# A change to a kernel

A Trainium2 kernel in Tile. Each change is traced through the code before it is run; then its result is given, and at the end why.

## The inputs

From the reference program:

~~~python
D_MODEL = 1024
BATCH = 1
SEQ = 2048
DEPTH = 1
CTX_LEN = 256
GRID_W = 64
D_INNER = 2 * D_MODEL
W_POOL = D_INNER // 2
W_SSD = D_INNER - W_POOL
POOL_WINDOWS = (2, 4, 8, 16)
N_POOL_GROUPS = len(POOL_WINDOWS)
POOL_GROUP_W = W_POOL // N_POOL_GROUPS
SSD_HEADDIM = 64
SSD_HEADS = W_SSD // SSD_HEADDIM
SSD_GROUPS = 4
SSD_HEADS_PER_GROUP = SSD_HEADS // SSD_GROUPS
D_STATE = 128
D_CONV = 4
CONV_LEFT = D_CONV // 2
CHUNK = 128
N_DIR = 2
GN = SSD_GROUPS * D_STATE
CONV_DIM = W_SSD + 2 * GN
OFF_POOL_Z = W_POOL
OFF_SSD_Z = 2 * W_POOL
OFF_XBC = 2 * W_POOL + W_SSD
OFF_DT = OFF_XBC + CONV_DIM
PROJ_DIM = OFF_DT + N_DIR * SSD_HEADS
EPS = 1e-6
kernel_name = "hybrid_pool_ssd_prefix_dit_block"
_first_inputs = setup_inputs
_narrow_inputs = setup_inputs
~~~

The reference program's inputs, by name, type and shape:

~~~text
x: float32 [1, 2048, 1024]
c: float32 [1, 1024]
ctx: float32 [1, 256, 1024]
c_ctx: float32 [1024]
norm_w: float32 [1, 1024]
w_ada: float32 [1, 1024, 3072]
b_ada: float32 [1, 3072]
w_in: float32 [1, 1024, 5152]
conv_w: float32 [1, 4, 2048]
conv_b: float32 [1, 2048]
a_log: float32 [1, 2, 16]
dt_bias: float32 [1, 2, 16]
d_skip: float32 [1, 16]
ssd_norm_w: float32 [1, 1024]
pool_w: float32 [1, 4, 256, 256]
pool_scale: float32 [1, 1024]
w_out: float32 [1, 2048, 1024]
final_norm_w: float32 [1024]
~~~

## The kernel

This version passes the check below. Parts that the changes do not touch are left out, as marked.

~~~python
from contextlib import ExitStack
import concourse.bass as bass
import concourse.tile as tile
from concourse import mybir
from concourse.masks import make_identity
from concourse._compat import with_exitstack
F32 = mybir.dt.float32
F32R = mybir.dt.float32r
AF = mybir.ActivationFunctionType
ALU = mybir.AluOpType
PSUM = bass.MemoryType.PSUM
DRAM = bass.MemoryType.DRAM
EPS = 1e-6
T = 2048
NCH = 16
NC2 = 18
WINDOWS = (2, 4, 8, 16)
@with_exitstack
def hybrid_block(ctx, tc, d, out):
    nc = tc.nc
    P = 128
    cpool = ctx.enter_context(tc.tile_pool(name="cpool", bufs=1))
    hmp = ctx.enter_context(tc.tile_pool(name="hmp", bufs=4))
    psum = ctx.enter_context(tc.tile_pool(name="psum", bufs=4, space=PSUM))
    drp = ctx.enter_context(tc.tile_pool(name="drp", bufs=1, space=DRAM))
    def slot(name, shape, dt):
        return hmp.tile(shape, dt, tag="slot", name=name)
    def pp(name):
        return psum.tile([P, 512], F32, tag="pp", name=name)
    def aux(name):
        return psum.tile([P, 512], F32, tag="aux", name=name)
    def const(name, shape, src=None, dt=F32, pool=None):
        t = (pool or cpool).tile(shape, dt, tag=name, bufs=1, name=name)
        if src is not None:
            nc.sync.dma_start(t, src)
        return t
    def dram(name, shape):
        return drp.tile(shape, F32, tag=name, name=name)
    def mm(o, l, r, start, stop):
        nc.tensor.matmul(o, l, r, start=start, stop=stop)
    s_xt = dram("s_xt", [NC2 * P, 1024])
# ... lines 42 to 54 left out
    rpool = rstack.enter_context(tc.tile_pool(name="rawp", bufs=2, side="right"))
    wpool = wstack.enter_context(tc.tile_pool(name="wpool", bufs=2, side="right"))
    dstack = ExitStack()
    dp = dstack.enter_context(tc.tile_pool(name="dtp", bufs=1, side="right"))
    cstack = ExitStack()
    cp = cstack.enter_context(tc.tile_pool(name="convp", bufs=3, side="right"))
    start = ExitStack()
    sp = start.enter_context(tc.tile_pool(name="startp", bufs=2))
    ccol = const("ccol", [P, 8, 2], d["ccol"])
    ident = const("ident", [P, P])
    make_identity(nc, ident)
    ones = sp.tile([P, P], F32, tag="ones", bufs=1, name="ones")
# ... lines 67 to 73 left out
    srow = sp.tile([P, 8, 32], F32, tag="srow", bufs=1, name="srow")
    nc.gpsimd.memset(srow, 0.0)
    def exp_table(after):
        with tc.issue_after(after.ins):
            nc.scalar.preload_act_table_set("natural_log_exp_and_others")
    exp_table(nc.scalar.activation(scol, ccol, AF.Silu))
    nc.vector.tensor_copy(srow[:, :, 0:2], scol)
    def rsqrt(pool, ms, n, nm):
        v = pool.tile([P, n], F32, tag="rv", name=f"rv{nm}")
        t = pool.tile([P, 2, n], F32, tag="rt", name=f"rt{nm}")
        *_, r = logrsqrt(pool, ms, v, t, n, nm, nc.vector)
        return r
    def logrsqrt(pool, ms, v, t, n, nm, eng):
        r = pool.tile([P, n], F32, tag="rr", name=f"rr{nm}")
# ... lines 88 to 95 left out
        nc.scalar.activation(r, r, AF.Exp, scale=-0.5)
# ... lines 97 to 103 left out
        eng.tensor_tensor(r, r, v, op=ALU.mult)
        yield r
    def diag(r, n, nm):
        dg = cp.tile([P, 512], F32, tag="cacc", name=f"dg{nm}")[:, 0:n * P]
        for j in range(n):
            nc.scalar.activation(dg[:, j * P:(j + 1) * P], ident, AF.Copy, scale=r[:, j:j + 1])
        return dg
    def ada_rows(ps, wa, k):
        for j in range(4):
            nc.tensor.matmul(ps[32 * j:32 * j + 32, :], srow[:, k, :], wa[:, j * 512:(j + 1) * 512],
                             start=k == 0, stop=k == 7, tile_position=(0, 32 * j), skip_group_check=True)
    class Tokens:
        def __init__(s, h, n, src, who, nm, raw=None, share=6):
            s.share = share
            s.h, s.n, s.src, s.who, s.nm, s.whole = h, n, src, who, nm, raw
        def load(s):
            nc.sync.dma_start(s.whole, s.src)
        def raw(s, k):
            if s.whole is not None:
                return s.whole[:, k, :]
            if k % 2 == 0:
                s.piece = rpool.tile([P, 2, s.n], F32, tag="wraw", name=f"raw_{s.nm}_{k}")
                nc.sync.dma_start(s.piece, s.src[:, k:k + 2, :])
            return s.piece[:, k % 2, :]
        def square(s, k):
            eng, first = (nc.gpsimd, 0) if k < s.share else (nc.vector, s.share)
            start = k == first
            sq = sp.tile([P, s.n], F32, tag=f"sqa{first > 0}" if start else "sq", bufs=1 if start else 2,
                         name=f"sq_{s.nm}_{k}")
            s.last = nc.scalar.activation(sq, s.raw(k), AF.Square, scale=1.0 / 32.0)
            if start:
                s.acc[first] = sq
            else:
                eng.tensor_tensor(s.acc[first], s.acc[first], sq, op=ALU.add)
        def squares(s):
            s.acc = {}
            order = (6, 7, 0, 1, 2, 3, 4, 5) if s.share == 6 else (4, 5, 0, 1, 6, 7, 2, 3)
            for k in order:
                s.square(k)
                yield
            nc.vector.tensor_tensor(s.acc[0], s.acc[0], s.acc[s.share], op=ALU.add)
        def mean(s):
            s.ms = aux(f"ms_{s.nm}")
            nt = s.n // P
            for j in range(nt):
                mm(s.ms[:, j:j + 1], s.acc[0][:, j * P:(j + 1) * P], ones[:, 0:1], True, True)
            v = sp.tile([P, nt], F32, tag="rv", name=f"rv{s.nm}")
            t = sp.tile([P, 2, nt], F32, tag="rt", name=f"rt{s.nm}")
            for r in logrsqrt(sp, s.ms[:, 0:nt], v, t, nt, s.nm, nc.vector if s.nm in ("c", "l0") else nc.gpsimd):
                yield
            s.dg = diag(r, nt, s.nm)
        def spread(s):
            s.pr = aux(f"rstd_{s.nm}")
            mm(s.pr[:, 0:s.n], ones, s.dg, True, True)
        def modulate(s):
            w = slice(s.who, s.who + 1)
            tts = []
            for k in range(10):
                if k < 8:
                    tt = sp.tile([P, s.n], F32, tag="tt", bufs=3, name=f"tt_{s.nm}_{k}")
# ... lines 164 to 171 left out
    def raw_weights(src, nm):
        raw = rpool.tile([P, 8, P], F32, tag="wraw", name=f"wraw_{nm}")
        nc.sync.dma_start(raw, src)
        return raw
    def split_weights(raw, nm, eng=nc.gpsimd):
        w = wpool.tile([P, 2, 8, P], F32R, tag="w", name=f"w_{nm}")
        nc.scalar.copy(w[:, 0], raw)
        eng.tensor_tensor(w[:, 1], raw, w[:, 0].bitcast(F32), op=ALU.subtract)
        return w
    def weights(src, nm):
        return split_weights(raw_weights(src, nm), nm)
    def project(ps, w, hm, between=None):
        for k in range(8):
            if between:
                between()
            mm(ps, w[:, 0, k, :], hm[:, 0, k, :], k == 0, False)
            mm(ps, w[:, 0, k, :], hm[:, 1, k, :], False, False)
            mm(ps, w[:, 1, k, :], hm[:, 0, k, :], False, k == 7)
    def project_dt(hm, n, c0, nm):
        ps = pp(f"pdt_{nm}")
        for k in range(8):
            mm(ps[:, 0:n], wd[:, k, :], hm[:, 0, k, :], k == 0, False)
            mm(ps[:, 0:n], wd[:, k, :], hm[:, 1, k, :], False, k == 7)
        yield
        dtc = sp.tile([64, 512], F32, tag="sq", name=f"dtc_{nm}")
        nc.scalar.copy(dtc[:, 0:n], ps[0:64, 0:n])
        yield
        pt = aux(f"pt_{nm}")
        for i in range(n // P):
            mm(pt[:, i * 32:(i + 1) * 32], dtc[:, i * P:(i + 1) * P], eye2, True, True)
        yield
        nc.vector.tensor_copy(dt_raw[:, c0:c0 + n // P, :].rearrange("p c h -> p (c h)"), pt[:, 0:n // 4])
    def conv_store(acc, u, ct, c0, n):
        if ct < 12:
            nc.vector.transpose(u[:, 0:n], acc)
            dst, col = (s_xt, ct * P) if ct < 8 else (s_bt, (ct - 8) * P)
            dst = dst[c0 * P:c0 * P + n, :].rearrange("(b j) c -> j b c", j=32)
            for a in range(4):
                nc.sync.dma_start(dst[:, :, col + 32 * a:col + 32 * a + 32],
                                  u[32 * a:32 * a + 32, 0:n].rearrange("j (b i) -> j b i", i=32))
        if ct >= 8:
            g, j = (ct - 8) % 4, (ct - 8) // 4
            nc.scalar.dma_start(s_bc[c0:c0 + n // P, g, :, j, :].rearrange("c p t -> p c t"),
                                acc.rearrange("p (c t) -> p c t", t=P))
    def conv(u, n, ct, c0):
        acc = cp.tile([P, 512], F32, tag="cacc", name=f"cacc_{ct}_{c0}")[:, 0:n]
        nc.scalar.activation(acc, u[:, 0:n], AF.Identity, scale=conv_w[:, ct, 0:1], bias=conv_b[:, ct:ct + 1])
        for k in range(1, 4):
            nc.vector.scalar_tensor_tensor(acc, u[:, k:k + n], conv_w[:, ct, k:k + 1], acc,
                                           op0=ALU.mult, op1=ALU.add)
        nc.scalar.activation(acc, acc, AF.Silu)
        conv_store(acc, u, ct, c0, n)
    class Columns:
        def __init__(s, ct):
            s.ct, s.u, s.ready, s.ps = ct, None, [], {}
        def spill(s, ps, c0, n):
            u = cp.tile([P, 516], F32, tag="u", bufs=5, name=f"us{s.ct}_{c0}")[:, 0:n]
            nc.scalar.copy(u, ps[:, 0:n])
            nc.sync.dma_start(s_raw[s.ct, :, c0:c0 + n], u)
        def recall(s, b):
            u = cp.tile([P, 516], F32, tag="u", bufs=5, name=f"ur{s.ct}_{b}")
            n = 256 if b == 4 else 512
            lo, hi = (0 if b in (0, 4) else 2), (0 if b in (3, 4) else 1)
            if not lo:
                nc.gpsimd.memset(u[:, 0:2], 0.0)
            if not hi:
                nc.gpsimd.memset(u[:, n + 2:n + 3], 0.0)
            nc.sync.dma_start(u[:, 2 - lo:n + 2 + hi], s_raw[s.ct, :, 512 * b - lo:512 * b + n + hi])
            conv(u, n, s.ct, 4 * b)
        def context(s):
            s.pc = pp(f"pc{s.ct}")
            project(s.pc[:, 0:256], s.w, hc)
        def context_out(s):
            u = cp.tile([P, 516], F32, tag="u", bufs=5, name=f"uc{s.ct}")
            nc.gpsimd.memset(u[:, 0:2], 0.0)
            nc.gpsimd.memset(u[:, 258:260], 0.0)
            nc.scalar.copy(u[:, 2:258], s.pc[:, 0:256])
            s.ready.append((u, 256, s.ct, 16))
        def block(s, b):
            s.ps[b] = pp(f"px{s.ct}_{b}")
            project(s.ps[b], s.w, hm[b])
        def block_out(s, b):
            u = cp.tile([P, 516], F32, tag="u", bufs=5, name=f"u{s.ct}_{b}")
            nc.scalar.copy(u[:, 2:514], s.ps[b])
            if b == 0:
                nc.gpsimd.memset(u[:, 0:2], 0.0)
            else:
                nc.gpsimd.tensor_copy(u[:, 0:2], s.u[:, 512:514])
                nc.gpsimd.tensor_copy(s.u[:, 514:515], u[:, 2:3])
                s.ready.append((s.u, 512, s.ct, 4 * (b - 1)))
            if b == 3:
                nc.gpsimd.memset(u[:, 514:515], 0.0)
                s.ready.append((u, 512, s.ct, 12))
            s.u = u
        def conv(s):
            while s.ready:
                conv(*s.ready.pop(0))
    hc = dp.tile([P, 2, 8, 256], F32R, tag="hc", name="hc")
    dt_raw = const("dt_raw", [P, NC2, 32], pool=dp)
    wd = sp.tile([P, 8, P], F32R, tag="wd", bufs=1, name="wd")
    ctxt = Tokens(hc, 256, d["ctxT"], 1, "c", wpool.tile([P, 8, 256], F32, tag="w", name="xc"))
# ... lines 273 to 275 left out
    def latent(b, raw=None):
        tok.append(Tokens(None, 512, d["xT"][b], 0, f"l{b}", raw, (4, 4, 6, 6)[b]))
        if raw is not None:
            tok[b].load()
    def latent_slot(b):
        tok[b].h = slot(f"hm{b}", [P, 2, 8, 512], F32R)
        hm.append(tok[b].h)
    xs = slot("xs", [P, 2, 8, 512], F32)
    maps_wl = [cp.tile([P, 516], F32, tag="u", bufs=5, name=f"wl{g}")[:, 0:512].rearrange("p (a b) -> p a b", a=2)
               for g in range(4)]
    def map_input(g):
        src = cu[:, 2048 * g:2048 * g + 2048] if g < 2 else xs[:, 1, 4 * g - 8:4 * g - 4].rearrange("p a b -> p (a b)")
        return src.rearrange("p (a b) -> p a b", a=2)
    def map_result(g):
        return cu[:, 2048 * (g ^ 2):2048 * (g ^ 2) + 2048].rearrange("p (k t) -> p k t", k=8)
    def map_load(g):
        nc.sync.dma_start(maps_wl[g], d["pool_w"][g])
        nc.sync.dma_start(map_input(g), d["w_uT"][g])
    def pool_map(g):
        for k in range(8):
            ps = pp(f"pw{g}_{k}")
            for a in range(2):
                mm(ps[:, 0:256], map_input(g)[:, a, k * P:(k + 1) * P], maps_wl[g][:, a, :], a == 0, a == 1)
            nc.scalar.copy(map_result(g)[:, k, :], ps[:, 0:256])
    def map_store(g):
        for a in range(2):
            nc.sync.dma_start(s_wp[2 * g + a], map_result(g)[:, :, a * P:(a + 1) * P])
    def load_ada(k):
        nc.sync.dma_start(ada[k // 4][:, k % 4, :], d["w_ada"][k * P:(k + 1) * P, 0:2048])
    cols = [Columns(ct) for ct in range(16)]
    map_load(0)
    latent(0, xs[:, 0])
    ctxt.load()
    map_load(1)
    norm_w = const("norm_w", [P, 8], d["norm_w"], pool=dp)
# ... lines 311 to 319 left out
    draw = cp.tile([P, 516], F32, tag="u", bufs=5, name="draw")[:, 0:256].rearrange("p (k h) -> p k h", k=8)
# ... lines 321 to 326 left out
    conv_b = const("conv_b", [P, 16], d["conv_b"], pool=dp)
    dtb_row = const("dtb_row", [P, 32], d["dt_bias"].broadcast_to([P, 32]), pool=dp)
    a_row = const("a_row", [P, 32], d["a_log"].broadcast_to([P, 32]), pool=dp)
    nc.vector.memset(wd.bitcast(F32), 0.0)
    pm = pp("pm")
    pool_map(0)
    squares = tok[0].squares()
    for _ in range(4):
        next(squares)
    def rows(*ks):
        for k in ks:
            ada_rows(pm, ada[k // 4][:, k % 4, :], k)
    for _ in squares:
        pass
    chain = tok[0].mean()
    next(chain)
    for _ in ctxt.squares():
        pass
    for _ in chain:
        pass
    pool_map(1)
    tok[0].spread()
    rows(0, 1)
    for _ in ctxt.mean():
# ... lines 351 to 356 left out
    rows(4, 5)
    ctxt.spread()
    cols[0].w = split_weights(raws[0], "x0")
    rows(6, 7)
    pmc = aux("pmc")
    mrow = sp.tile([P, 512], F32, tag="tt", bufs=3, name="mrow")
    nc.vector.tensor_copy(mrow, pm)
    for i in range(4):
        nc.tensor.transpose(pmc[:, i * P:(i + 1) * P], mrow[:, i * P:(i + 1) * P], ident)
    nc.vector.tensor_tensor(mod.rearrange("p (j i) w -> p j i w", i=4),
                            pmc.rearrange("p (i j w) -> p j i w", i=4, j=4)[:, :, :, 0:2],
                            b_mod.rearrange("p (j i) -> p j i", i=4).unsqueeze(3).broadcast_to([P, 4, 4, 2]),
                            op=ALU.add)
    nc.vector.scalar_tensor_tensor(acol, mod[:, 8:16, :], 1.0,
                                   norm_w.unsqueeze(2).broadcast_to([P, 8, 2]),
                                   op0=ALU.add, op1=ALU.mult)
    cols[1].w = split_weights(raws[1], "x1")
# ... lines 374 to 387 left out
    def ahead(*blocks):
        for b in blocks:
            yield from tok[b].squares()
            yield from tok[b].mean()
            tok[b].spread()
    for b in range(4):
        if b > 0:
# ... lines 395 to 418 left out
    tabs = ctx.enter_context(tc.tile_pool(name="tabs", bufs=1))
# ... lines 420 to 426 left out
    af_t = const("af_t", n4, pool=tabs)
    ee_t = const("ee_t", n4, pool=tabs)
    dec_t = const("dec_t", n4, pool=tabs)
    nrb_t = const("nrb_t", [P, NCH, 16], pool=tabs)
    def dt_tables():
        nc.vector.tensor_tensor(
            dt_t.rearrange("p d c h -> p c d h"), dt_raw.rearrange("p c (d h) -> p c d h", h=16),
            dtb_row.rearrange("p (d h) -> p d h", h=16).unsqueeze(1).broadcast_to([P, NC2, 2, 16]), op=ALU.add)
        u, z, q = ee_t, dec_t, af_t
        nc.vector.scalar_tensor_tensor(u, dt_t, -1.0, dt_t, op0=ALU.mult, op1=ALU.max)
        yield
        nc.scalar.activation(u, u, AF.Exp, scale=-1.0)
        nc.scalar.activation(a_row, a_row, AF.Exp)
        yield
        nc.vector.tensor_scalar(z, u, 2.0, None, op0=ALU.add)
# ... lines 442 to 449 left out
        nc.vector.scalar_tensor_tensor(dt_t, dt_t, 0.0, q, op0=ALU.max, op1=ALU.add)
        adt = ee_t
        nc.vector.tensor_scalar(a_row, a_row, -1.0, None, op0=ALU.mult)
        nc.vector.tensor_tensor(
            adt, dt_t, a_row.rearrange("p (d h) -> p d h", h=16).unsqueeze(2).broadcast_to(n4), op=ALU.mult)
        for s, tri in ((0, triU), (1, triL)):
            ps = aux(f"cum{s}")
            mm(ps[:, 0:288], tri, adt[:, s].rearrange("p c h -> p (c h)"), True, True)
            nc.vector.tensor_copy(af_t[:, s].rearrange("p c h -> p (c h)"), ps[:, 0:288])
        nc.sync.dma_start(s_af, af_t)
        nc.sync.dma_start(dec_t[:, 0], s_af[127:128, 0].broadcast_to([P, NC2, 16]))
        nc.sync.dma_start(dec_t[:, 1], s_af[0:1, 1].broadcast_to([P, NC2, 16]))
        nc.vector.tensor_scalar(nrb_t, af_t[:, 1, 0:NCH, :], -1.0, None, op0=ALU.mult)
        yield
        nc.scalar.activation(ee_t, af_t, AF.Exp)
        nc.scalar.activation(dec_t, dec_t, AF.Exp)
        for s in range(2):
            for a in range(2):
                pt = aux(f"rowt{s}{a}")
                nc.tensor.transpose(
                    pt[:, 0:P], af_t[:, s, 8 * a:8 * a + 8, :].rearrange("p c h -> p (c h)"), ident)
                rt = cp.tile([P, 516], F32, tag="u", bufs=5, name=f"rt{s}{a}")
                rt = rt[:, 0:P]
# ... lines 473 to 475 left out
    gp = gstack.enter_context(tc.tile_pool(name="gatep", bufs=1))
    gacc = gp.tile([P, 1024], F32, tag="gacc", name="gacc")
    def gate_row(k):
        wg = rpool.tile([P, 1024], F32, tag="wraw", name=f"wg{k}")
# ... lines 480 to 484 left out
        if k == 7:
            brow = rpool.tile([1, 1024], F32, tag="wraw", name="brow")
            nc.sync.dma_start(brow, d["b_g"])
            nc.vector.tensor_tensor(gacc[0:1, :], gacc[0:1, :], brow, op=ALU.add)
            for j in range(2):
                gb = aux(f"gb{j}")
                mm(gb, allone, gacc[:, 512 * j:512 * j + 512], True, True)
                nc.scalar.copy(gacc[:, 512 * j:512 * j + 512], gb)
    def prep(k):
        hi, lo = room[:, k % 2, 0, :], room[:, k % 2, 1, :]
        raw = lo.bitcast(F32)
        nc.sync.dma_start(raw, d["w_out"][k * P:(k + 1) * P, :])
        leave()
        nc.vector.scalar_tensor_tensor(raw, raw, rowscale[:, k:k + 1], gacc, op0=ALU.mult, op1=ALU.mult)
        nc.scalar.copy(hi, raw)
        nc.gpsimd.tensor_tensor(lo, raw, hi.bitcast(F32), op=ALU.subtract)
        done.append((s_wo[k], room[:, k % 2]))
    done = []
    def leave():
        for dst, w in done:
            nc.sync.dma_start(dst, w.bitcast(F32))
        done.clear()
# ... lines 507 to 509 left out
    for ct in range(2, 16):
# ... lines 511 to 518 left out
        elif ct == 12:
            room = dp.tile([P, 2, 8, 256], F32R, tag="hc", name="wos")
# ... lines 521 to 536 left out
    tabs2 = ctx.enter_context(tc.tile_pool(name="tabs2", bufs=1))
    dskip = const("dskip", [P, 16], d["d_skip"].broadcast_to([P, 16]), pool=tabs2)
    mcol = const("mcol", [P, 1], pool=tabs2)
    nc.vector.memset(mcol, 1.0 / 256.0)
    hst = const("hst", [P, 4, 256], pool=tabs2)
    def h4(t):
        return t.rearrange("p (h q) -> p h q", q=64)
    def decb(s, c, g):
        return dec_t[:, s, c, 4 * g:4 * g + 4].unsqueeze(2).broadcast_to([P, 4, 64])
    def sweep(bp):
        items = [(c, g) for g in range(4) for c in (16, 17)]
        items += [(c, g) for c in range(NCH - 1, -1, -1) for g in range(4)]
        hb, s0, held = {}, {}, []
        w_t = const("w_t", n4, pool=bp)
        for s, l in ((0, 127), (1, 0)):
            nc.sync.dma_start(w_t[:, s], s_af[l:l + 1, s].broadcast_to([P, NC2, 16]))
        nc.vector.tensor_tensor(w_t, w_t, af_t, op=ALU.subtract)
        yield
        with tc.issue_after(silus[-1].ins):
            nc.scalar.activation(w_t, w_t, AF.Exp)
        nc.vector.tensor_tensor(w_t, w_t, dt_t, op=ALU.mult)
        def fetch(c, g):
            xt = bp.tile([P, 256], F32, tag="xt", bufs=3, name=f"xt{c}_{g}")
            nc.sync.dma_start(xt, s_xt[c * P:c * P + P, 256 * g:256 * g + 256])
            bl = bp.tile([P, P], F32, tag="bl", bufs=3, name=f"bl{c}_{g}")
            nc.sync.dma_start(bl, s_bt[c * P:c * P + P, P * g:P * g + P])
            return xt, bl
        def first(c, g, xt, bl):
            bt = bp.tile([P, 2, P], F32R, tag="bt", name=f"bt{c}_{g}")
            nc.scalar.copy(bt[:, 0], bl)
            nc.vector.tensor_tensor(bt[:, 1], bl, bt[:, 0].bitcast(F32), op=ALU.subtract)
            xw = bp.tile([P, 2, 4, 64], F32, tag="xw", name=f"xw{c}_{g}")
            for s in range(2):
                nc.vector.tensor_tensor(
                    xw[:, s], h4(xt),
                    w_t[:, s, c, 4 * g:4 * g + 4].unsqueeze(2).broadcast_to([P, 4, 64]), op=ALU.mult)
            xw = xw.rearrange("p s h q -> p (s h q)")
            xh = bp.tile([P, 512], F32R, tag="xh", name=f"xh{c}_{g}")
            nc.scalar.copy(xh, xw)
            xr = bp.tile([P, 512], F32R, tag="xr", name=f"xr{c}_{g}")
            nc.gpsimd.tensor_tensor(xr, xw, xh.bitcast(F32), op=ALU.subtract)
            tk = bp.tile([P, 2, 256], F32, tag="tk", bufs=3, name=f"tkw{c}_{g}") if c < NCH else None
            if c < NCH:
                nc.gpsimd.tensor_tensor(h4(tk[:, 0, :]), h4(xt),
                                        dskip[:, 4 * g:4 * g + 4].unsqueeze(2).broadcast_to([P, 4, 64]), op=ALU.mult)
            return tk, bt, xh, xr
        def second(c, g, tk, bt, xh, xr):
            ps = aux(f"st{c}_{g}")
            mm(ps, bt[:, 0], xh, True, False)
            mm(ps, bt[:, 1], xh, False, False)
            mm(ps, bt[:, 0], xr, False, True)
            if c == 16:
                s0[g] = bp.tile([P, 512], F32, tag="xw", name=f"s0_{g}")
                nc.scalar.copy(s0[g], ps)
                return
            if c == 17:
                nc.vector.tensor_tensor(h4(hst[:, g]), h4(s0[g][:, 0:256]), decb(0, 17, g), op=ALU.mult)
                nc.vector.tensor_tensor(hst[:, g], hst[:, g], ps[:, 0:256], op=ALU.add)
                hb[g] = bp.tile([P, 256], F32, tag="hb", bufs=5, name=f"hb_{g}")
                nc.vector.tensor_tensor(h4(hb[g]), h4(ps[:, 256:512]), decb(1, 16, g), op=ALU.mult)
                nc.vector.tensor_tensor(hb[g], hb[g], s0[g][:, 256:512], op=ALU.add)
                return
            nc.scalar.copy(tk[:, 1, :], ps[:, 0:256])
            nc.scalar.dma_start(s_tok[c, g, :, 0:2, :], tk)
            nc.sync.dma_start(s_tok[c, g, :, 2, :], hb[g])
            if c > 0:
                nh = bp.tile([P, 256], F32, tag="hb", bufs=5, name=f"hb{c}_{g}")
# ... lines 604 to 606 left out
        fetched = [fetch(*items[0])]
        for k, it in enumerate(items):
            if k + 1 < len(items):
                fetched.append(fetch(*items[k + 1]))
# ... lines 611 to 616 left out
    def z_product(w, j, b, between=None):
        ps = pp(f"pz{j}_{b}")
        project(ps, w, hm[b], between)
        return ps
    def z_gate(t, ps, j, b):
        silu = nc.scalar.activation(t, ps, AF.Silu)
        nc.scalar.dma_start(s_bc[4 * b:4 * b + 4, j // 2, :, 2 + j % 2, :].rearrange("c p t -> p c t"),
                            t.rearrange("p (c t) -> p c t", t=P))
        return silu
    def z_block(ep, w, j, b, between=None):
        t = ep.tile([P, 512], F32, tag="ev", name=f"z{j}_{b}")
        return z_gate(t, z_product(w, j, b, between), j, b)
    with tc.tile_pool(name="sweepp", bufs=2) as bp, tc.tile_pool(name="evp", bufs=3) as ep:
# ... lines 630 to 632 left out
        def between():
            count[0] += 1
            if count[0] * len_sweep >= len_between * taken[0]:
                taken[0] += 1
                next(sw, None)
        upper = (2, 3)
        for j in range(8):
# ... lines 640 to 644 left out
            for src, dst, fn in ((d["w_zp"][j], s_zp, AF.Silu), (s_wp[j], s_v, AF.Copy)):
                w = weights(src, f"p{j}_{fn}")
                for i, b in enumerate(upper):
                    t = ep.tile([P, 512], F32, tag="ev", name=f"e{j}_{b}_{fn}")
# ... lines 649 to 655 left out
    ep = estack.enter_context(tc.tile_pool(name="evq", bufs=2, side="right"))
    lower = (0, 1)
    order = (6, 7, 4, 5, 2, 3, 0, 1)
    sources = []
    for i, j in enumerate(order):
        if i < 4:
            sources.append((d["w_z"][i], f"z{i}"))
# ... lines 663 to 665 left out
    def following():
        w = ahead.pop(0)
        if sources:
            ahead.append(weights(*sources.pop(0)))
        return w
    def box_pair(xp, j, inv):
        win = WINDOWS[j // 2]
        hw = win // 2
        va = xp.tile([P, 48, 64], F32, tag="va", bufs=2, name=f"va{j}")
        nc.gpsimd.memset(va[:, 0:hw, :], 0.0)
        nc.gpsimd.memset(va[:, 32 + hw:32 + win, :], 0.0)
        vf = va[:, hw:hw + 32, :]
        nc.sync.dma_start(vf[:, 16:32, :].rearrange("p r q -> p (r q)"), s_v[j])
# ... lines 679 to 683 left out
        zt = xp.tile([P, T], F32, tag="zt", name=f"zt{j}")
# ... lines 685 to 690 left out
        bufs = [bx[:, 0:3072], bx[:, 3072:6144]]
        cur = va
        n, step, which = 32 + win, 1, 0
        while step < win:
# ... lines 695 to 697 left out
            else:
                cw = 64 + win
                full = bufs[which][:, 0:32 * cw].rearrange("p (r q) -> p r q", q=cw)
                nc.gpsimd.memset(full[:, :, 0:hw], 0.0)
                nc.gpsimd.memset(full[:, :, 64 + hw:cw], 0.0)
                dst = full[:, :, hw:hw + 64]
                n = 32
# ... lines 705 to 725 left out
    wout = [slot("wout0", [P, 4, 2, 1024], F32R)]
    def prepare(k):
        nc.sync.dma_start(wout[k // 4][:, k % 4].bitcast(F32), s_wo[k])
    with tc.tile_pool(name="boxp", bufs=1) as xp:
        for i, j in enumerate(order):
            if j % 2 == 0:
                inv = bx[:, 6144:8192]
                nc.sync.dma_start(inv, d["inv"][j // 2:j // 2 + 1].broadcast_to([P, T]))
            if i < 4:
                w = following()
# ... lines 736 to 738 left out
            if i >= 4:
                prepare(i - 4)
    class Step:
        def __init__(s, c, g):
            s.c, s.g, s.nm, s.hs = c, g, f"{c}_{g}", slice(4 * g, 4 * g + 4)
        def load(s):
            c, g, nm, hs = s.c, s.g, s.nm, s.hs
            s.bc = lp.tile([P, 4, P], F32, tag="bc", bufs=3, name=f"bc{nm}")
            nc.sync.dma_start(s.bc, s_bc[c, g])
            s.e1 = lp.tile([P, 4, P], F32, tag="e1", name=f"e1{nm}")
            nc.sync.dma_start(s.e1, s_rows[0:1, c, hs, :].broadcast_to([P, 4, P]))
            s.e2 = lp.tile([P, 4, P], F32, tag="e2", name=f"e2{nm}")
            nc.sync.dma_start(s.e2, s_rows[1:2, c, hs, :].broadcast_to([P, 4, P]))
            s.tk = lp.tile([P, 2, 256], F32, tag="tk", bufs=3, name=f"tk{nm}")
            nc.sync.dma_start(s.tk[:, 0, :], s_xt[c * P:c * P + P, 256 * g:256 * g + 256])
            nc.sync.dma_start(s.tk[:, 1, :], s_tok[c, g, :, 0, :])
            s.st = lp.tile([P, 2, 256], F32, tag="st", name=f"st{nm}")
            nc.sync.dma_start(s.st, s_tok[c, g, :, 1:3, :])
        def load_pool(s):
            s.yl = yp_.tile([P, 2, P], F32, tag="yl", name=f"yl{s.nm}")
            nc.sync.dma_start(s.yl, s_yp[s.c, :, 2 * s.g:2 * s.g + 2, :])
        def exponents(s):
            for h in range(4):
                i = 4 * s.g + h
                nc.vector.scalar_tensor_tensor(s.e1[:, h, :], s.e1[:, h, :], af_t[:, 0, s.c, i:i + 1], s.e2[:, h, :],
                                               op0=ALU.subtract, op1=ALU.min)
        def shift(s):
            for h in range(4):
                nc.scalar.activation(s.e2[:, h, :], s.e2[:, h, :], AF.Identity,
                                     bias=nrb_t[:, s.c, 4 * s.g + h:4 * s.g + h + 1])
        def scores(s):
            s.pc = aux(f"cb{s.nm}")
            mm(s.pc[:, 0:P], s.bc[:, 0, :], s.bc[:, 1, :], True, True)
        def carried(s):
            g = s.g
            s.po = aux(f"yo{s.nm}")
            mm(s.po[:, 0:256], s.bc[:, 1, :], hst[:, g], True, True)
            mm(s.po[:, 256:512], s.bc[:, 1, :], s.st[:, 1, :], True, True)
        def mask(s):
            s.cbl = mp.tile([P, 2, P], F32, tag="cbl", bufs=1, name=f"cbl{s.nm}")
            nc.vector.tensor_tensor(s.cbl[:, 0, :], s.pc[:, 0:P], triU, op=ALU.mult)
            nc.vector.tensor_tensor(s.cbl[:, 1, :], s.pc[:, 0:P], triL, op=ALU.mult)
        def steps_mix(s):
            s.m = mp.tile([P, 4, P], F32, tag="m", name=f"m{s.nm}")
            for h in range(4):
                i = 4 * s.g + h
                nc.scalar.activation(s.m[:, h, :], s.cbl[:, 0, :], AF.Copy, scale=dt_t[:, 0, s.c, i:i + 1])
        def decay(s):
            nc.scalar.activation(s.e1, s.e1, AF.Exp)
        def mix(s):
            for h in range(4):
                i = 4 * s.g + h
                nc.vector.scalar_tensor_tensor(s.m[:, h, :], s.cbl[:, 1, :], dt_t[:, 1, s.c, i:i + 1], s.m[:, h, :],
                                               op0=ALU.mult, op1=ALU.add)
        def mix2(s):
            nc.vector.tensor_tensor(s.m, s.m, s.e1, op=ALU.mult)
        def from_states(s):
            c, hs, nm = s.c, s.hs, s.nm
            s.yt = mp.tile([P, 2, 256], F32, tag="yt", name=f"yt{nm}")
            nc.vector.tensor_tensor(s.yt.rearrange("p s (h q) -> p s h q", q=64),
                                    s.po.rearrange("p (s h q) -> p s h q", s=2, q=64),
                                    ee_t[:, :, c, hs].unsqueeze(3).broadcast_to([P, 2, 4, 64]), op=ALU.mult)
        def state(s):
            c, g = s.c, s.g
            if c < NCH - 1:
                nc.gpsimd.tensor_tensor(h4(hst[:, g]), h4(hst[:, g]), decb(0, c, g), op=ALU.mult)
                nc.gpsimd.tensor_tensor(hst[:, g], hst[:, g], s.st[:, 0, :], op=ALU.add)
        def split_hi(s, src, pool, tag, bufs):
            y = pool.tile([P, 2, 2, P], F32R, tag=tag, bufs=bufs, name=f"{tag}{s.nm}")
            nc.scalar.copy(y[:, 0], src)
            return y
        def split_lo(s, src, y):
            nc.gpsimd.tensor_tensor(y[:, 1], src, y[:, 0].bitcast(F32), op=ALU.subtract)
        def pool_hi(s):
            s.yp = s.split_hi(s.yl, kp if s.g % 2 else yp_, "yp", 1)
        def pool_lo(s):
            s.split_lo(s.yl, s.yp)
        def outputs(s):
            s.py = aux(f"y{s.nm}")
            for a in range(2):
                for k, src in enumerate((s.tk[:, 1, :], s.yt[:, 0, :], s.yt[:, 1, :])):
                    nc.tensor.matmul(s.py[:, a * P:(a + 1) * P], src[:, a * P:(a + 1) * P], ident,
                                     start=(a, k) == (0, 0), stop=False, is_transpose=True, skip_group_check=True)
            for a in range(2):
                o = s.py[:, a * P:(a + 1) * P]
                for i in range(2):
                    h = 2 * a + i
                    nc.tensor.matmul(o[64 * i:64 * i + 64, :], s.tk[:, 0, 64 * h:64 * h + 64], s.m[:, h, :],
                                     start=False, stop=True, skip_group_check=True)
        def gate(s):
            nm = s.nm
            s.yg = mp.tile([P, 2, P], F32, tag="yg", name=f"yg{nm}")
            nc.vector.tensor_tensor(s.yg, s.py[:, 0:256].rearrange("p (a t) -> p a t", a=2), s.bc[:, 2:4, :],
                                    op=ALU.mult)
        def squares(s):
            nm = s.nm
            s.sq = (dec_t, af_t)[s.g % 2][:, 1, 0:NCH, :].rearrange("p (a c) h -> p a (c h)", a=2)
            nc.scalar.activation(s.sq, s.yg, AF.Square)
        def square_sum(s):
            s.v = s.sq[:, 0, :]
            nc.vector.tensor_tensor(s.v, s.v, s.sq[:, 1, :], op=ALU.add)
        def norm_mm(s):
            s.pn = aux(f"n{s.nm}")
            mm(s.pn[:, P:P + 1], s.v, mcol, True, True)
        def norm1(s):
            v = kp.tile([P, 1], F32, tag="rv", name=f"rv{s.nm}")
            t = kp.tile([P, 2, 1], F32, tag="rt", name=f"rt{s.nm}")
            s.rs = logrsqrt(kp, s.pn[:, P:P + 1], v, t, 1, s.nm, nc.vector)
            next(s.rs)
        def norm2(s, _):
            s.r = next(s.rs)
        def diag(s):
            s.dg = kp.tile([P, P], F32, tag="dg", name=f"dg{s.nm}")
            nc.scalar.activation(s.dg, ident, AF.Copy, scale=s.r)
        def spread(s):
            mm(s.pn[:, 0:P], allone, s.dg, True, True)
        def scale(s):
            nc.vector.tensor_tensor(s.yg, s.yg, s.pn[:, 0:P].unsqueeze(1).broadcast_to([P, 2, P]), op=ALU.mult)
        def ssd_hi(s):
            s.ys = s.split_hi(s.yg, kp, "ys", 2)
        def ssd_lo(s):
            s.split_lo(s.yg, s.ys)
        def out(s, half, i):
            outproj(s, half, i)
    pos, xrs, stats_, held = {}, {}, {}, []
    def outproj(s, half, i):
        c, g = s.c, s.g
        if (half, g, i) == (0, 0, 0):
            pos[c] = [pp(f"po{c}_{j}") for j in range(2)]
        y = s.ys if half else s.yp
        js = [slice(512 * j, 512 * j + 512) for j in range(2)]
        def rows(y, g, i, j):
            wo = wout[2 * half + g // 2][:, 2 * (g % 2) + i]
            mm(pos[c][j], y[:, 0, i, :], wo[:, 0, js[j]], (half, g, i) == (0, 0, 0), False)
            mm(pos[c][j], y[:, 0, i, :], wo[:, 1, js[j]], False, False)
            mm(pos[c][j], y[:, 1, i, :], wo[:, 0, js[j]], False, (half, g, i) == (1, 3, 1))
        if c < NCH - 1 or half == 0 or g < 2:
            for j in range(2):
# ... lines 877 to 886 left out
    def residual(c, j, m):
        xr, po, w = xrs[c], pos[c], 1024 // m
        js, k = slice(w * j, w * j + w), w * j % 512
        nc.vector.tensor_tensor(xr[:, js], xr[:, js], po[w * j // 512][:, k:k + w], op=ALU.add)
    def squared(c, j, m):
        po, w = pos[c], 1024 // m
        if j == 0:
            stats_[c] = wp2.tile([P, 4], F32, tag="st", name=f"st{c}")[:, 0:m]
        k = w * j % 512
        nc.scalar.activation(po[w * j // 512][:, k:k + w], xrs[c][:, w * j:w * j + w], AF.Square, scale=1.0 / 32.0,
                             accum_out=stats_[c][:, j:j + 1])
    def final(c):
# ... lines 899 to 906 left out
        v = wp2.tile([P, 1], F32, tag="rv", name=f"rvf{c}")
        t = wp2.tile([P, 2, 1], F32, tag="rt", name=f"rtf{c}")
# ... lines 909 to 925 left out
    lp = ctx.enter_context(tc.tile_pool(name="loadp", bufs=2))
    mp = ctx.enter_context(tc.tile_pool(name="mixp", bufs=2))
    wout.append(slot("wout1", [P, 4, 2, 1024], F32R))
    done = set()
    def do(i, *what):
        if 0 <= i < n and (i, what) not in done:
            done.add((i, what))
            getattr(steps[i], what[0])(*what[1:])
    for i in (4, 5):
        w = following()
        for b in lower:
            z_block(ep, w, i, b)
        if i == 4:
            prepare(i)
    estack.close()
    yp_ = ctx.enter_context(tc.tile_pool(name="poolp", bufs=2))
    ws = [following() for _ in range(2)]
    def z_tail(ps, j, b):
        t = lp.tile([P, 4, P], F32, tag="e2", name=f"z{j}_{b}")
        return z_gate(t.rearrange("p c t -> p (c t)"), ps, j, b)
    ORDER = (
        ("f1", 0, None),
        ("norm1", 1, ('norm1',)),
        ("out00", 2, ('out', 0, 0)),
        ("f5", 0, None),
        ("mix2", 0, ('mix2',)),
        ("ln", 1, ('norm2', 0)),
        ("f6", 0, None),
        ("shift", -1, ('shift',)),
        ("from_states", 0, ('from_states',)),
        ("radd", 1, ('norm2', 1)),
        ("f8", 0, None),
        ("scores", -1, ('scores',)),
        ("rexp", 1, ('norm2', 2)),
        ("ssd_lo", 2, ('ssd_lo',)),
        ("newt", 1, ('norm2', 3)),
        ("diag", 1, ('diag',)),
        ("f0", 0, None),
        ("out10", 3, ('out', 1, 0)),
        ("state", 0, ('state',)),
        ("mask", -1, ('mask',)),
        ("outputs", 0, ('outputs',)),
        ("exponents", -1, ('exponents',)),
        ("steps_mix", -1, ('steps_mix',)),
        ("out01", 2, ('out', 0, 1)),
        ("decay", -1, ('decay',)),
        ("carried", -1, ('carried',)),
        ("f2", 0, None),
        ("pool_hi", 0, ('pool_hi',)),
        ("gate", 0, ('gate',)),
        ("mix", -1, ('mix',)),
        ("f4", 0, None),
        ("rb", 1, ('spread',)),
        ("scale", 1, ('scale',)),
        ("squares", 0, ('squares',)),
        ("square_sum", 0, ('square_sum',)),
        ("out11", 3, ('out', 1, 1)),
        ("f3", 0, None),
        ("f7", 0, None),
        ("norm_mm", 0, ('norm_mm',)),
        ("f9", 0, None),
        ("ssd_hi", 1, ('ssd_hi',)),
        ("pool_lo", 0, ('pool_lo',)),
    )
    ends = []
    def advance(e):
        e[1] = next(e[0], None)
        if e[1] is None:
            ends.remove(e)
    def logs():
        nc.scalar.preload_act_table_set("natural_log_exp_and_others")
    zps = {}
    def z(j, b):
        zps[j, b] = z_product(ws[j - 6], j, b)
    def zg(j, b):
        z_tail(zps[j, b], j, b)
    def work():
        nonlocal kp
        wstack.close()
        kp = ctx.enter_context(tc.tile_pool(name="workp", bufs=2))
    def more():
        wout.append(slot(f"wout{len(wout)}", [P, 4, 2, 1024], F32R))
    kp = None
    other = {f.__name__: f for f in (prepare, z, zg, logs, work, more)}
    RAMP = """
    0:load prepare/5 1:load 0:scores 0:carried 0:shift 0:mask 0:exponents 1:shift 0:steps_mix
    logs 0:decay z/6/0 1:scores 1:carried zg/6/0 z/7/0 0:mix 0:from_states prepare/6
    0:mix2 1:mask 1:exponents 2:load 1:steps_mix 1:decay zg/7/0 2:scores 2:carried more
    1:from_states 1:mix 0:outputs z/6/1 prepare/7 0:load_pool
    0:gate 2:mask 1:mix2 prepare/8 1:load_pool 0:squares 2:shift
    2:steps_mix 0:square_sum 2:exponents 1:outputs 0:norm_mm z/7/1 more work zg/6/1
    0:state 3:load 2:from_states 1:gate 0:pool_hi 1:squares zg/7/1 logs 0:norm1
    1:square_sum 0:norm2/0 1:pool_hi 2:decay 2:mix 0:pool_lo 1:pool_lo 3:scores 1:norm_mm 0:out/0/0
    0:out/0/1 1:norm1 0:norm2/1 0:norm2/2 0:norm2/3 0:diag 0:spread 2:mix2 3:mask 2:outputs 1:out/0/0 0:scale 3:carried 1:out/0/1
    0:ssd_hi 3:shift 2:state 0:ssd_lo 1:state 2:gate 3:steps_mix 2:squares 2:square_sum 3:exponents 2:norm_mm
    1:norm2/0
    """
    with tc.manual_schedule():
        for p in RAMP.split():
            i, *what = p.split(":")
            name, *args = (what or [i])[0].split("/")
            args = [int(x) for x in args]
            if what:
                do(int(i), name, *args)
            else:
                other[name](*args)
    for k in range(9, 16):
        prepare(k)
    rstack.close()
    wp2 = ctx.enter_context(tc.tile_pool(name="outp", bufs=2, side="right"))
    fw = wp2.tile([P, 1024], F32, tag="fw", bufs=1, name="fw")
    nc.sync.dma_start(fw, d["final_norm_w"].broadcast_to([P, 1024]))
    with tc.manual_schedule():
        for t in range(-1, n + 12):
            do(t + 1, "load")
            do(t, "load_pool")
            c, k = divmod(t - 6, 4)
            if k == 0 and 0 <= c < NCH:
                xrs[c] = wp2.tile([P, 1024], F32, tag="xr", name=f"xr{c}")
                nc.sync.dma_start(xrs[c], d["x"][c * P:(c + 1) * P, :])
            for name, lag, what in ORDER:
                i = t - lag
                if what:
                    do(i, *what)
                for e in ends:
                    if e[1] == name:
                        advance(e)
                        break
                if what == ("out", 1, 1) and 0 <= i < n and steps[i].g == 3:
                    ends.append([final(steps[i].c), None])
                    advance(ends[-1])
        assert not ends
def kernel(**inputs):
    import numpy as np
# ... lines 1060 to 1063 left out
    def col(a, n):
        return a.reshape(n, 128).T
    def wtiles(w):
        return w.reshape(8, 128, -1, 128).transpose(2, 1, 0, 3)
# ... lines 1068 to 1070 left out
        def count(n):
            t = np.arange(n)
            return np.clip(t + win - win // 2, 0, n) - np.clip(t - win // 2, 0, n)
# ... lines 1074 to 1101 left out
    }
    nc = bacc.Bacc("TRN2", target_bir_lowering=False, num_devices=1)
    feed, aps = {}, {}
    for k, a in arrays.items():
        a = np.ascontiguousarray(a)
        feed[f"in_{k}_dram"] = a
        aps[k] = nc.dram_tensor(f"in_{k}_dram", a.shape, mybir.dt.from_np(a.dtype), kind="ExternalInput").ap()
    out = nc.dram_tensor("out_0_dram", (1, 2048, 1024), F32, kind="ExternalOutput").ap()
    with tile.TileContext(nc, schedule_with_timeline_sim=True) as tc:
        hybrid_block(tc, aps, out)
    r = run_bass_kernel_spmd(nc, [feed], core_ids=[0])
    return r.results[0]["out_0_dram"]
~~~

## The check

Each version is built for the chip and then run in the instruction-level simulator with its race detector on. The run must end, and the outputs must be finite and agree with the reference within bounds. A version can fail by a data race, a semaphore race, a deadlock, NaN or inf, wrong values, a read of memory that it has not written, or a refusal by the build. The simulator fills memory that was never written with NaN and refuses most reads of bytes that still belong to an earlier tile. Tile gives a tile its slot at its first write; tiles of one tag take their slots in the order in which the code first writes them, while other ready work may be reordered; a deadlock over slots is found when the kernel is built.

## Change 1, to the kernel above

~~~diff
--- before.py
+++ after.py
@@ -762,6 +762,10 @@
                 i = 4 * s.g + h
                 nc.vector.scalar_tensor_tensor(s.e1[:, h, :], s.e1[:, h, :], af_t[:, 0, s.c, i:i + 1], s.e2[:, h, :],
                                                op0=ALU.subtract, op1=ALU.min)
+        def ends(s):
+            s.cw = mp.tile([P, 2, 4, P], F32, tag="cw", bufs=1, name=f"cw{s.nm}")
+            nc.scalar.activation(s.cw[:, 0], s.e1, AF.Exp)
+            nc.scalar.activation(s.cw[:, 1], s.e2, AF.Exp)
         def shift(s):
             for h in range(4):
                 nc.scalar.activation(s.e2[:, h, :], s.e2[:, h, :], AF.Identity,
@@ -769,11 +773,6 @@
         def scores(s):
             s.pc = aux(f"cb{s.nm}")
             mm(s.pc[:, 0:P], s.bc[:, 0, :], s.bc[:, 1, :], True, True)
-        def carried(s):
-            g = s.g
-            s.po = aux(f"yo{s.nm}")
-            mm(s.po[:, 0:256], s.bc[:, 1, :], hst[:, g], True, True)
-            mm(s.po[:, 256:512], s.bc[:, 1, :], s.st[:, 1, :], True, True)
         def mask(s):
             s.cbl = mp.tile([P, 2, P], F32, tag="cbl", bufs=1, name=f"cbl{s.nm}")
             nc.vector.tensor_tensor(s.cbl[:, 0, :], s.pc[:, 0:P], triU, op=ALU.mult)
@@ -793,11 +792,8 @@
         def mix2(s):
             nc.vector.tensor_tensor(s.m, s.m, s.e1, op=ALU.mult)
         def from_states(s):
-            c, hs, nm = s.c, s.hs, s.nm
-            s.yt = mp.tile([P, 2, 256], F32, tag="yt", name=f"yt{nm}")
-            nc.vector.tensor_tensor(s.yt.rearrange("p s (h q) -> p s h q", q=64),
-                                    s.po.rearrange("p (s h q) -> p s h q", s=2, q=64),
-                                    ee_t[:, :, c, hs].unsqueeze(3).broadcast_to([P, 2, 4, 64]), op=ALU.mult)
+            for k, eng in enumerate((nc.vector, nc.gpsimd)):
+                eng.tensor_tensor(s.cw[:, k], s.cw[:, k], s.bc[:, 1:2, :].broadcast_to([P, 4, P]), op=ALU.mult)
         def state(s):
             c, g = s.c, s.g
             if c < NCH - 1:
@@ -816,15 +812,16 @@
         def outputs(s):
             s.py = aux(f"y{s.nm}")
             for a in range(2):
-                for k, src in enumerate((s.tk[:, 1, :], s.yt[:, 0, :], s.yt[:, 1, :])):
-                    nc.tensor.matmul(s.py[:, a * P:(a + 1) * P], src[:, a * P:(a + 1) * P], ident,
-                                     start=(a, k) == (0, 0), stop=False, is_transpose=True, skip_group_check=True)
+                nc.tensor.matmul(s.py[:, a * P:(a + 1) * P], s.tk[:, 1, a * P:(a + 1) * P], ident,
+                                 start=a == 0, stop=False, is_transpose=True, skip_group_check=True)
             for a in range(2):
                 o = s.py[:, a * P:(a + 1) * P]
-                for i in range(2):
-                    h = 2 * a + i
-                    nc.tensor.matmul(o[64 * i:64 * i + 64, :], s.tk[:, 0, 64 * h:64 * h + 64], s.m[:, h, :],
-                                     start=False, stop=True, skip_group_check=True)
+                for k, (x, y) in enumerate(((hst[:, s.g], s.cw[:, 0]), (s.st[:, 1, :], s.cw[:, 1]),
+                                            (s.tk[:, 0, :], s.m))):
+                    for i in range(2):
+                        h = 2 * a + i
+                        nc.tensor.matmul(o[64 * i:64 * i + 64, :], x[:, 64 * h:64 * h + 64], y[:, h, :],
+                                         start=False, stop=k == 2, skip_group_check=True)
         def gate(s):
             nm = s.nm
             s.yg = mp.tile([P, 2, P], F32, tag="yg", name=f"yg{nm}")
@@ -951,7 +948,6 @@
         ("mix2", 0, ('mix2',)),
         ("ln", 1, ('norm2', 0)),
         ("f6", 0, None),
-        ("shift", -1, ('shift',)),
         ("from_states", 0, ('from_states',)),
         ("radd", 1, ('norm2', 1)),
         ("f8", 0, None),
@@ -962,23 +958,24 @@
         ("diag", 1, ('diag',)),
         ("f0", 0, None),
         ("out10", 3, ('out', 1, 0)),
-        ("state", 0, ('state',)),
         ("mask", -1, ('mask',)),
         ("outputs", 0, ('outputs',)),
-        ("exponents", -1, ('exponents',)),
+        ("state", 0, ('state',)),
         ("steps_mix", -1, ('steps_mix',)),
         ("out01", 2, ('out', 0, 1)),
-        ("decay", -1, ('decay',)),
-        ("carried", -1, ('carried',)),
+        ("ends", -1, ('ends',)),
+        ("gate", 0, ('gate',)),
+        ("mix", -1, ('mix',)),
+        ("squares", 0, ('squares',)),
+        ("square_sum", 0, ('square_sum',)),
+        ("shift", -1, ('shift',)),
         ("f2", 0, None),
         ("pool_hi", 0, ('pool_hi',)),
-        ("gate", 0, ('gate',)),
-        ("mix", -1, ('mix',)),
+        ("exponents", -1, ('exponents',)),
         ("f4", 0, None),
         ("rb", 1, ('spread',)),
         ("scale", 1, ('scale',)),
-        ("squares", 0, ('squares',)),
-        ("square_sum", 0, ('square_sum',)),
+        ("decay", -1, ('decay',)),
         ("out11", 3, ('out', 1, 1)),
         ("f3", 0, None),
         ("f7", 0, None),
@@ -1008,16 +1005,16 @@
     kp = None
     other = {f.__name__: f for f in (prepare, z, zg, logs, work, more)}
     RAMP = """
-    0:load prepare/5 1:load 0:scores 0:carried 0:shift 0:mask 0:exponents 1:shift 0:steps_mix
-    logs 0:decay z/6/0 1:scores 1:carried zg/6/0 z/7/0 0:mix 0:from_states prepare/6
-    0:mix2 1:mask 1:exponents 2:load 1:steps_mix 1:decay zg/7/0 2:scores 2:carried more
-    1:from_states 1:mix 0:outputs z/6/1 prepare/7 0:load_pool
-    0:gate 2:mask 1:mix2 prepare/8 1:load_pool 0:squares 2:shift
-    2:steps_mix 0:square_sum 2:exponents 1:outputs 0:norm_mm z/7/1 more work zg/6/1
-    0:state 3:load 2:from_states 1:gate 0:pool_hi 1:squares zg/7/1 logs 0:norm1
+    0:load prepare/5 1:load 0:scores 0:ends 0:shift 0:mask 0:exponents 0:steps_mix
+    logs 0:decay z/6/0 1:scores zg/6/0 z/7/0 0:mix 0:from_states prepare/6
+    0:mix2 1:mask 2:load zg/7/0 2:scores more
+    0:outputs 0:state 0:load_pool 1:steps_mix 1:ends 0:gate 1:shift 1:exponents 1:decay 1:mix 1:from_states
+    z/6/1 prepare/7 1:mix2 0:squares prepare/8 1:load_pool
+    0:square_sum 1:outputs 1:state 0:norm_mm z/7/1 more work zg/6/1 2:mask 2:steps_mix 2:ends
+    1:gate 3:load 2:shift 2:exponents 2:from_states 0:pool_hi 1:squares zg/7/1 logs 0:norm1
     1:square_sum 0:norm2/0 1:pool_hi 2:decay 2:mix 0:pool_lo 1:pool_lo 3:scores 1:norm_mm 0:out/0/0
-    0:out/0/1 1:norm1 0:norm2/1 0:norm2/2 0:norm2/3 0:diag 0:spread 2:mix2 3:mask 2:outputs 1:out/0/0 0:scale 3:carried 1:out/0/1
-    0:ssd_hi 3:shift 2:state 0:ssd_lo 1:state 2:gate 3:steps_mix 2:squares 2:square_sum 3:exponents 2:norm_mm
+    0:out/0/1 1:norm1 0:norm2/1 0:norm2/2 0:norm2/3 0:diag 0:spread 2:mix2 3:mask 2:outputs 2:state 1:out/0/0 0:scale 1:out/0/1
+    0:ssd_hi 3:steps_mix 3:ends 0:ssd_lo 2:gate 3:shift 2:squares 2:square_sum 3:exponents 2:norm_mm
     1:norm2/0
     """
     with tc.manual_schedule():
~~~

### Trace

1. Hunks.
 - `ends`: new `mp` tag `cw`, bufs=1, [P,2,4,P] F32; two ScalarE Exps from `s.e1` and `s.e2`.
 - `carried` is removed: one `aux` bank per step, and the PE read of `hst` and `st[:,1]`.
 - `from_states`: `yt` and its `po`/`ee_t` reads go; VectorE and GpSimd multiply `cw[:,0]`, `cw[:,1]` by `bc[:,1:2]`.
 - `outputs`: two transposes instead of six; twelve matmuls with K=128, M=64, N=128.
 - `ORDER`: `state` after `outputs`, `ends` before `shift`/`exponents`, gate and squares earlier.
 - `RAMP`: reordered; in particular `1:exponents` leaves the place before `2:load`, and `2:exponents` the place before `zg/6/1`.

2. Algebra of the moved decay. Is exp of the raw rows the factor `ee_t` supplied? `exponents` forms `e1 - af_t[:,0]`, and `shift` adds `nrb_t = -af_t[:,1]` to `e2`, so the rows act as af forward and reverse over t; `ee_t` was `Exp(af_t)`. The rows' store is partly left out (dt_tables). `bc[:,1]` is C as [n,t], so `hst[n,hq].T @ (C*exp)` gives [hq,t], the transpose of the old product. The printed lines agree.

3. Operands. `cw`, `bc`, `hst`, `st` and `tk` are SBUF F32; the GpSimd operation touches no PSUM. `bc[:, 1:2, :].broadcast_to([P,4,P])` matches `cw[:,k]`. `x[:, 64h:64h+64]` is [128,64], `y[:,h,:]` is [128,128], and `o[64i:64i+64]` is [64,128]. Shapes fit.

4. PSUM flags. The a=0 transpose has start=True and writes 128 partitions, so its clear covers the bank in all four quadrants. The a=1 transpose finds columns 128:256 clear and overwrites. An fp32 transpose sets its bits, as the Trainium skill's PSUM page measures, so the twelve start=False matmuls add. Each output sums one transpose and three products. `gate` reads after the last.

5. Does `state` overwrite `hst[:,g]` before `outputs` reads it? RAMP has `0:outputs 0:state`, `1:outputs 1:state`, `2:outputs 2:state`; ORDER has `outputs` directly before `state`. Step 4's `outputs`, at t=4, follows state of step 0. The order holds.

6. `cw` with one slot. First write 0:ends in line 1; 1:ends in line 4 after `0:outputs`; 2:ends in line 6 after `1:outputs`; 3:ends in line 10 after `2:outputs`. In the loop `outputs`(t) precedes `ends`(t+1). `cbl` likewise: 0:mix precedes 1:mask, 1:mix precedes 2:mask, 2:mix precedes 3:mask. No cycle from these tags.

7. Space in `mp`: `cw` adds 2*4*128*4 = 4096 B; `yt` removed 2 slots of 2048 B. Net zero.

8. `st`, bufs=2: 2:load writes st_2, which needs st_0 released by 0:outputs and 0:state in line 4. The writer is a sync DMA, the readers are PE and GpSimd. 0:outputs needs only mix2, from_states and data already loaded, none behind that DMA. The sync queue merely stalls.

9. `e2`, bufs=2 (from `loadp`). `z_tail` allocates from it too: `lp.tile([P, 4, P], F32, tag="e2", ...)`, written by ScalarE's `Silu` in `z_gate`. First writes in code order: e2_0 (0:load), e2_1 (1:load), z6_0 (zg/6/0), e2_2 (2:load), z7_0 (zg/7/0), z6_1 (zg/6/1), z7_1 or e2_3 later. z6_0 takes e2_0's slot: 0:ends, 0:shift and 0:exponents all stand in line 1, so it is free in time.

10. Next trip: e2_2 and z7_0, both in line 3: `0:mix2 1:mask 2:load zg/7/0 2:scores more`. Who still needs e2_1? `1:ends 1:shift 1:exponents`, now in line 4. Formerly `1:shift` was in line 1 and `1:exponents` stood before `2:load`, so the slot was free by then.
 If slots come from a free pool, e2_2 takes z6_0's slot after its store. Then z7_0 finds e2_1 live (readers in line 4) and e2_2 live (readers 2:ends in line 6, 2:shift and 2:exponents in line 7). Its Silu on ScalarE must wait for 1:ends, 1:shift and 1:exponents. 1:ends and 1:shift are ScalarE instructions placed after that Silu; 1:exponents on VectorE needs 1:shift. So the Silu waits on instructions behind it.

11. Does strict alternation of slots escape? Then the slots are e2_0:0, e2_1:1, z6_0:0, e2_2:1, z7_0:0, z6_1:1. The e2_2 DMA on sync waits for line 4; 2:scores needs only bc_2, issued before e2_2. z6_1 needs e2_2's slot: `zg/6/1` is in line 6, ahead of `2:ends` in the same line and of `2:shift 2:exponents` in line 7. Its Silu on ScalarE waits for 2:ends and 2:shift, both later on ScalarE. The cycle returns one trip later. In the old RAMP `2:shift` and `2:exponents` preceded `zg/6/1`.

12. Could the blocks be reordered? The RAMP is inside `with tc.manual_schedule():`, whose name and use set the issue order by hand. If ScalarE work could be lifted over the blocked Silu, 1:ends could run once 0:outputs has run, and the cycle would open. The printed code points the other way, since the string is an explicit order.

13. Remaining places. `e1` of step 2 needs 0:mix2, which precedes 2:load. `bc` and `tk` have three slots; 3:load in line 7 follows 0:gate and 0:outputs. In the main loop `load`(t+1) follows mix2 and exponents of t-1, and no z_tail remains. `squares` writes halves `[:,1]` of `dec_t` and `af_t`, while `decb(0,...)` and `exponents` read halves 0. These are sound.

14. Weighing. Algebra, PSUM and space are consistent. The one fault met is the `e2` slot cycle in the ramp: under a free pool at zg/7/0. It would come up at the build, before any numeric comparison. The expected result is a deadlock over slots; the residual doubt is only whether the manual schedule allows lifting ScalarE work.

Verdict before the run: it deadlocks (chance of passing: 13 in 100).

### Result

The version deadlocked.

~~~text
DeadlockException: Deadlock detected!
Tile z7_0_9059 (needed by I-9060, InstActivation from kernel.py::622) is waiting for a slot of tag 'e2' of pool 'loadp' (bufs=2); all of that tag's slots are held by e20_1_8952, e20_2_9052.
Tile wout3_9185 (needed by I-9347, InstDMACopy from kernel.py::728) is waiting for a slot of tag 'slot' of pool 'hmp' (bufs=4); all of that tag's slots are held by hm1_750, wout0_7490, wout1_8801, wout2_9064.
Tile yl0_2_9359 (needed by I-9360, InstDMACopy from kernel.py::759) is waiting for a slot of tag 'yl' of pool 'poolp' (bufs=2); all of that tag's slots are held by yl0_0_9082, yl0_1_9138.
If the tiles on a line above must be live at the same time, raise bufs= for their tag or give some of them another tag.
  line 1107, in kernel: with tile.TileContext(nc, schedule_with_timeline_sim=True) as tc:
~~~

## Trying a fix

Step 10 found it: z7_0 waits for tag e2 (bufs=2), held by e20_1 and e20_2; the wout3 and yl0_2 lines likely follow from it. The repair writes z7_0 before 2:load, so that it takes z6_0's slot while step 1 keeps its own.

~~~diff
--- before.py
+++ after.py
@@ -1008,5 +1008,5 @@
     0:load prepare/5 1:load 0:scores 0:ends 0:shift 0:mask 0:exponents 0:steps_mix
     logs 0:decay z/6/0 1:scores zg/6/0 z/7/0 0:mix 0:from_states prepare/6
-    0:mix2 1:mask 2:load zg/7/0 2:scores more
+    0:mix2 1:mask zg/7/0 2:load 2:scores more
     0:outputs 0:state 0:load_pool 1:steps_mix 1:ends 0:gate 1:shift 1:exponents 1:decay 1:mix 1:from_states
     z/6/1 prepare/7 1:mix2 0:squares prepare/8 1:load_pool
~~~

z7_0 follows z6_0's store, and e20_2 follows z7_0's. z6_1 then takes the slot of e20_1, released in line 4; e20_3 follows z6_1, and z7_1 follows 2:exponents in line 7. No space is added. The sync queue still stalls at st_2 until 0:state, which needs nothing behind it. The residual risk is a second fault hidden by the build failure, such as the Exps' values or the left-out row store. Chance of passing: 83 in 100.

The patched version passed the check.

The run confirms that first writing z7_0 before e20_2 lets the ramp be built, and that no hidden second fault fails the check; the patched version was not run on a chip. One swap cures the fault and keeps the whole change. It gives up the start of step 2's `e2` load before z7_0's store. A separate tag in `z_tail` would be another place, at the price of space.

## Why change 1 failed

The deciding rule is that a tile waits until a slot of its tag is free, so that slot must not depend, directly or through another engine, on an instruction placed behind the waiting one on its own engine. It comes from the message and the code's order under `tc.manual_schedule()`. In the passing kernel `1:shift` stood in line 1 and `1:exponents` before `2:load`, so step 1 was finished with its `e2` tile before `zg/7/0`. Change 1 puts both with `1:ends` in line 4, behind the `Silu` of `zg/7/0`, while `2:load` ahead of that `Silu` takes the other slot.

On a chip. The build stops while the instructions are being ordered, so no program exists and nothing reaches a chip.

The trace in hindsight. Step 10 decided it. The result settles step 11's alternative: z7_0 waits while e20_1 and e20_2 hold the slots, so slots come from the free pool and are not shared by strict alternation. The patched version agrees: alternation would give z7_0 the slot of step 1, whose readers are still in line 4, yet it passed. The result also settles step 12's doubt, since ScalarE work was not lifted over the blocked `Silu`.

Step 11's "The cycle returns one trip later" is conditional on alternation. In the patched version `zg/6/1` still stands ahead of `2:ends` and passes, because by then `1:exponents` has freed a slot. Step 2 rested partly on left-out lines of dt_tables.

To carry over. When a hand-ordered schedule moves the readers of a tile later, or the first write of another tile of its tag earlier, list every other writer of that tile's tag, helpers included, and check that no slot it needs waits, directly or through another engine, for an instruction issued after it on its own engine.
